# A change to a kernel

A Trainium2 kernel in raw Bass. Each change is traced through the code before it is run; then its result is given, and at the end why.

## The inputs

From the reference program:

~~~python
D_MODEL = 2048
BATCH = 1
SEQ = 256
DEPTH = 1
ATTN_WIDTH = D_MODEL // 2
CONV_WIDTH = D_MODEL - ATTN_WIDTH
D_MIX = ATTN_WIDTH + CONV_WIDTH
DIFF_HEAD_DIM = 64
N_DIFF_HEADS = ATTN_WIDTH // (2 * DIFF_HEAD_DIM)
CONV_KERNEL = 31
Q_BLOCK = 128
PEER_HEADS = 8
PEER_KEYS = 128
N_EXPERTS = PEER_KEYS * PEER_KEYS
PEER_TOPK = 16
PEER_KEY_DIM = 256
PEER_TOK_BLOCK = 64
EPS = 1e-6
IN_COLS = 3 * ATTN_WIDTH + 2 * CONV_WIDTH
kernel_name = "hybrid_diffattn_conformer_peer_block"
_drawn_inputs = setup_inputs
def setup_inputs(seed: int = 0) -> dict:
    key = jax.random.key(seed)
    ks = jax.random.split(key, 24)
    D = D_MODEL
    f32 = jnp.float32
    nrm = lambda k, shape, s: jax.random.normal(k, shape, f32) * s
    gain = lambda k, shape: 1.0 + nrm(k, shape, 0.05)
    return {
        "x": nrm(ks[0], (BATCH, SEQ, D), 1.0),
        "c": nrm(ks[1], (BATCH, D), 1.0),
        "w_ada": nrm(ks[2], (DEPTH, D, 6 * D), 0.2 * D ** -0.5),
        "b_ada": nrm(ks[3], (DEPTH, 6 * D), 0.01),
        "g_pre_mix": gain(ks[4], (DEPTH, D)),
        "g_post_mix": gain(ks[5], (DEPTH, D)),
        "g_pre_ffn": gain(ks[6], (DEPTH, D)),
        "g_post_ffn": gain(ks[7], (DEPTH, D)),
        "w_in": nrm(ks[8], (DEPTH, D, IN_COLS), D ** -0.5),
        "lambda_q1": nrm(ks[9], (DEPTH, DIFF_HEAD_DIM), 0.1),
        "lambda_k1": nrm(ks[10], (DEPTH, DIFF_HEAD_DIM), 0.1),
        "lambda_q2": nrm(ks[11], (DEPTH, DIFF_HEAD_DIM), 0.1),
        "lambda_k2": nrm(ks[12], (DEPTH, DIFF_HEAD_DIM), 0.1),
        "g_subln": gain(ks[13], (DEPTH, 2 * DIFF_HEAD_DIM)),
        "conv_w": nrm(ks[14], (DEPTH, CONV_KERNEL, CONV_WIDTH), CONV_KERNEL ** -0.5),
        "conv_b": nrm(ks[15], (DEPTH, CONV_WIDTH), 0.01),
        "conv_ln_g": gain(ks[16], (DEPTH, CONV_WIDTH)),
        "conv_ln_b": nrm(ks[17], (DEPTH, CONV_WIDTH), 0.01),
        "w_out": nrm(ks[18], (DEPTH, D_MIX, D), D_MIX ** -0.5),
        "peer_wq": nrm(ks[19], (DEPTH, D, PEER_HEADS * PEER_KEY_DIM), D ** -0.5),
        "peer_k1": nrm(ks[20], (DEPTH, PEER_KEYS, PEER_KEY_DIM // 2), (PEER_KEY_DIM // 2) ** -0.5),
        "peer_k2": nrm(ks[21], (DEPTH, PEER_KEYS, PEER_KEY_DIM // 2), (PEER_KEY_DIM // 2) ** -0.5),
        "peer_u": nrm(ks[22], (DEPTH, N_EXPERTS, D), D ** -0.5),
        "peer_v": nrm(ks[23], (DEPTH, N_EXPERTS, D), (PEER_HEADS * PEER_TOPK) ** -0.5),
    }
def setup_inputs(seed=0):
    import zlib
    import numpy as np
    out = dict(_drawn_inputs(seed))
    spreads = {}
    factors = {'g_pre_mix': 3.672,
     'g_post_mix': 4.355,
     'g_post_ffn': 8.0,
     'lambda_q1': 8.0,
     'lambda_k1': 8.0,
     'lambda_k2': 31.777,
     'g_subln': 5.113,
     'conv_b': 8.0,
     'conv_ln_g': 5.733,
     'conv_ln_b': 8.0,
     'lambda_q2': 2.778}
    for name, (base, spread) in spreads.items():
        noise = np.random.default_rng([zlib.crc32(name.encode()), seed]).standard_normal(out[name].shape)
        drawn = base * np.exp(spread * noise) if base else spread * noise
        out[name] = __import__('jax').numpy.asarray(drawn.astype(out[name].dtype))
    for name, factor in factors.items():
        out[name] = (out[name] * factor).astype(out[name].dtype)
    return out
~~~

## The kernel

This version passes the check below. Parts that the changes do not touch are left out, as marked.

~~~python
from contextlib import ExitStack
import math
import concourse.bass as bass
from concourse import mybir
P = 128
D = 2048
T = 256
KC = D // P
HEADS = 8
HEAD_DIM = 64
TAPS = 31
PAD = TAPS - 1
CONV_CHUNKS = 8
PEER_HEADS = 8
KEYS = 128
# ... lines 16 to 18 left out
SCALE = 1.0 / math.sqrt(HEAD_DIM)
# ... lines 20 to 23 left out
WIDE = 8
UNIT = 1024
UCH = UNIT // P
IN_BLOCKS = 40
BLOCKS = D // P
EXPERT_BLOCKS = KEYS
EARLY = 2 * 2 * PEER_HEADS
def at(i, step, first):
    return first if i is None else i * step + first
STEPS = {"w": 1, "p": 2, "a": 1}
class Phase:
    def __init__(self, before, n, pattern, group=None, row=0, ring=RAW):
        assert len(pattern) % ring == 0
        self.ring, self.before = ring, before
# ... lines 38 to 40 left out
        self.n, self.pattern, self.group, self.row = n, pattern, group, row
        self.u = before.u_end if before else 0
        self.first = {k: before.end[k] if before else 0 for k in "wpa"}
        self.per = len(pattern)
# ... lines 45 to 47 left out
        self.s, self.s_per, self.s_end = (x["w"] + x["p"] for x in (self.first, self.each, self.end))
        self.block = self.s // 2
# ... lines 50 to 57 left out
        ph = self.before
# ... lines 59 to 64 left out
    def done(self, j, i):
        kind = self.pattern[j]
# ... lines 67 to 69 left out
PH_SCALE = Phase(PH_SHIFT, KC // 4, "aaaaaaaa", 1, ring=WIDE)
PH_GLU = Phase(PH_SCALE, BLOCKS // 4, "ppaappaa", 2, ring=WIDE)
PH_CONV = Phase(PH_GLU, BLOCKS // 4, "ppaappaa", 2, PH_GLU.n * 2, WIDE)
PH_QKV = Phase(PH_CONV, (IN_BLOCKS - BLOCKS) // 6, 2 * "ppappapp", 3, ring=WIDE)
PH_ATT = Phase(PH_QKV, (KC - 2 * PH_QKV.n) // 2, "aaaa", 3, PH_QKV.n * 2)
PH_OUT = Phase(PH_ATT, BLOCKS // 2, "wwaawwaa", 4)
PH_WQ = Phase(PH_OUT, BLOCKS // 2, "wwww")
PH_EARLY = Phase(PH_WQ, EARLY // 2, "pppp")
PH_GATE = Phase(PH_EARLY, KC // 2, "wwawwawwawwa", 5)
PH_UP = Phase(PH_GATE, (EXPERT_BLOCKS - EARLY) // 2 - 2 * PH_GATE.n, "wwww")
PH_DOWN = Phase(PH_UP, EXPERT_BLOCKS // 2, "wwww")
# ... lines 81 to 89 left out
def build_block(nc, x, c, w_ada, b_ada, g_vecs, w_in, lambdas, g_subln, conv_w, conv_vecs,
                w_out, peer_wq, peer_keys, peer_u, peer_v, out):
    with ExitStack() as ctx:
        def sb(name, shape, dt=F32):
            return ctx.enter_context(nc.sbuf_tensor(name, shape, dt))
        def sem(name):
            return ctx.enter_context(nc.semaphore(name))
        big = sb("big", [P, KEYS * T])
        routed_v = big[:, :].rearrange("p (i t) -> p i t", t=T)
        routed_by_token = big[:, :].rearrange("p (i t) -> p t i", t=T)
# ... lines 100 to 107 left out
        xT = region(0, KC, T)
        hT = region(4096, KC, T)
        proj = region(8192, IN_BLOCKS, T)
        convT = region(8192, CONV_CHUNKS, T)
        conv_sq = region(10240, CONV_CHUNKS, T)
        mixT = region(8192, KC, T)
        squares = region(12288, KC, T)
        acc_even = region(18432, D)
        acc_odd = region(6144, D)
        head_row = region(20480, HEADS, P)
        head_col = region(21504, HEADS, HEADS)
# ... lines 119 to 125 left out
        conv_v = region(31864, 3, CONV_CHUNKS)
        lam_in = region(31888, 4, HEAD_DIM)
        stat = region(32144, 2, T)
        keysT = region(16384, 2, KEYS)
        rs = region(16640, T)
        o_sq = region(4096, HEADS, T)
        o_rs = region(31888, T)
# ... lines 133 to 158 left out
        ones = sb("ones", [P, P])
# ... lines 160 to 163 left out
        mod = sb("mod", [P, 6, KC])
# ... lines 165 to 167 left out
        sel_T = scratch[:, 0:3 * T].rearrange("p (a b) -> p a b", b=T)
        acc_last = scratch[:, 0:D]
        gel = sb("gel", [P, 2, T])
        def four_rows(v):
            return v.rearrange("p (t k) -> p t k", k=P)
        oh1 = (four_rows(raw[:, 2, 0:512]), four_rows(raw[:, 3, 0:512]), four_rows(scratch[:, 768:1280]),
# ... lines 174 to 179 stand in the diff
        sums = [tiny[:, 16:20], tiny[:, 20:24]]
        rcp = [tiny[:, 24:28], tiny[:, 28:32]]
        ps = ctx.enter_context(nc.psum_tensor("ps", [P, 8, 512], F32))
        x_saved = nc.dram_tensor("x_saved", (P, KC * T), F32, kind="Internal").ap()
        landed = [sem(f"landed{j}") for j in range(WIDE)]
        x_in, small_in = sem("x_in"), sem("small_in")
        hi_ready, lo_ready, split_used, ada_used = (sem("hi_ready"), sem("lo_ready"), sem("split_used"),
                                                    sem("ada_used"))
        lo_pool = sem("lo_pool")
        unit_done = {"w": lo_ready, "p": lo_pool, "a": ada_used}
        gemm_evac = sem("gemm_evac")
        consts, pool = sem("consts"), sem("pool")
        vec, s_first = sem("vec"), sem("s_first")
        sq_ready, ss_ready, var_ready, rs_ready = (sem("sq_ready"), sem("ss_ready"), sem("var_ready"),
                                                   sem("rs_ready"))
        silu_c, mod_sum, mod_ready = sem("silu_c"), sem("mod_sum"), sem("mod_ready")
        t_ready, h_hi, h_made, h_ready = sem("t_ready"), sem("h_hi"), sem("h_made"), sem("h_ready")
        glu_ready, tap = sem("glu_ready"), sem("tap")
        s_ready, s_read, neg_max, exp_done = sem("s_ready"), sem("s_read"), sem("neg_max"), sem("exp_done")
        a_ready, aT_ready, aT_copied = sem("a_ready"), sem("aT_ready"), sem("aT_copied")
        o_ready, o_copied, vt_ready, vt_copied = sem("o_ready"), sem("o_copied"), sem("vt_ready"), sem("vt_copied")
        lam_dots, lam_e = sem("lam_dots"), sem("lam_e")
        conv_stat = sem("conv_stat")
        conv_sq_ready, z_ready, y_ready = sem("conv_sq_ready"), sem("z_ready"), sem("y_ready")
# ... lines 204 to 209 stand in the diff
                                                                 sem("sel_ready"), sem("selT_ready"),
                                                                 sem("selT_copied"))
        oh_ready, gated_act, gated_pool, oh_used = (sem("oh_ready"), sem("gated_act"), sem("gated_pool"),
                                                    sem("oh_used"))
        w_evac, w_early, routed = sem("w_evac"), sem("w_early"), sem("routed")
        at_hi, at_lo, ff_copied, out_ready, out_done = (sem("at_hi"), sem("at_lo"), sem("ff_copied"),
                                                        sem("out_ready"), sem("out_done"))
        ada = w_ada.rearrange("(k p) n -> k p n", p=P)
        N_SMALL = 7
        block = ctx.enter_context(nc.Block())
        def low_part(engine, ph, j, i):
            s = ph.s + ph.nth(j)
            engine.wait_ge(hi_ready, at(i, ph.s_per, s + 1))
            steps = STEPS[ph.pattern[j]]
# ... lines 224 to 228 left out
        def _(sp):
            def slot_free(ph, j, i):
# ... lines 231 to 237 left out
                else:
                    before, place = ph, j - ph.ring + ph.per
                    steps = STEPS[ph.pattern[place]] * ph.each[ph.pattern[place]]
                    count = at(i, steps, ph.done(place, None) - steps)
                sp.wait_ge(unit_done[before.pattern[place]], count)
            def bring(ph, i, w, block0=0):
                for j, kind in enumerate(ph.pattern):
                    nth = ph.nth(j)
                    slot_free(ph, j, i)
                    per, src = (ph.each["a"], ada) if kind == "a" else (ph.s_per, w)
# ... lines 248 to 255 left out
                    if ph is PH_GATE and i is None and j in (2, 3):
                        sp.wait_ge(oh_used, T // 4)
                    sp.dma_start(ring[j % ph.ring], src).then_inc(landed[j % ph.ring], 16)
            for ph, w, block0 in ((PH_SHIFT, None, 0), (PH_SCALE, None, 0), (PH_GLU, w_in, 0),
                                  (PH_CONV, w_in, PH_CONV.block), (PH_QKV, w_in, BLOCKS), (PH_ATT, None, 0), (PH_OUT, w_out, 0),
                                  (PH_WQ, peer_wq, 0), (PH_EARLY, peer_u, 0), (PH_GATE, peer_u, EARLY),
                                  (PH_UP, peer_u, EARLY + 4 * PH_GATE.n), (PH_DOWN, peer_v, 0)):
                bring(ph, None, w, block0)
                with sp.Fori(1, ph.n) as i:
                    bring(ph, i, w, block0)
# ... lines 266 to 272 stand in the diff
        @block.gpsimd
        def _(gp):
            gp.memset(ones[:, :], 1.0).then_inc(consts, 1)
            gp.memset(ident[:, :], 0.0).then_inc(pool, 1)
            gp.wait_ge(pool, 1)
            gp.affine_select(out=ident[:, :], in_=ident[:, :], compare_op=ALU.not_equal, fill=1.0, base=0,
                             pattern=[[-1, P]], channel_multiplier=1).then_inc(consts, 1)
# ... lines 280 to 285 left out
            gp.wait_ge(pool, 3)
            gp.affine_select(out=distm[:, 0:128], in_=distm[:, 0:128], compare_op=ALU.is_ge, fill=FAR, base=0,
                             pattern=[[-1, 128]], channel_multiplier=1).then_inc(consts, 1)
            gp.affine_select(out=distm[:, 128:384], in_=distm[:, 128:384], compare_op=ALU.is_ge, fill=FAR,
                             base=128, pattern=[[-1, 256]], channel_multiplier=1).then_inc(consts, 1)
            gp.memset(head_row, 0.0).then_inc(pool, 1)
            gp.memset(head_col, 0.0).then_inc(pool, 1)
            gp.wait_ge(pool, 5)
            gp.affine_select(out=head_row, in_=head_row, compare_op=ALU.not_equal, fill=1.0, base=0,
                             pattern=[[-1, HEADS], [0, P]], channel_multiplier=1).then_inc(consts, 1)
# ... lines 296 to 313 stand in the diff
            act.dma_start(cT[:, :], c).then_inc(small_in, 16)
            act.dma_start(mod_b[:, :], b_ada).then_inc(small_in, 16)
            act.dma_start(gv[:, :, :], g_vecs).then_inc(small_in, 16)
            act.dma_start(gsub[:, :], g_subln).then_inc(small_in, 16)
            act.dma_start(conv_wt, conv_w).then_inc(small_in, 16)
            act.dma_start(conv_v, conv_vecs).then_inc(small_in, 16)
            act.dma_start(lam_in, lambdas.partition_broadcast(P)).then_inc(small_in, 16)
            act.wait_ge(small_in, 16 * N_SMALL)
            act.activation(cT[:, :], cT[:, :], ACT.Silu).then_inc(silu_c, 1)
            act.wait_ge(x_in, 16)
            act.activation(squares, xT, ACT.Square).then_inc(sq_ready, 1)
# ... lines 325 to 338 left out
            def hi(ph, j, i):
                s = ph.s + ph.nth(j)
                act.wait_ge(landed[j % ph.ring], ph.landed(j, i))
                if s >= 2 or i is not None:
                    act.wait_ge(split_used, at(i, ph.s_per, s - 1))
                act.activation(w_hi[:, s % 2, :], ring[j % ph.ring], ACT.Copy).then_inc(hi_ready, 1)
            def chunk(buf, b0, i, per):
                if i is None:
                    return buf[:, b0, :]
                return buf[:, bass.ds(i * per + b0, 1), :].rearrange("p o t -> p (o t)")
            def whole(b0, i, per):
                act.wait_ge(split_used, at(i, 2 * per, 2 * b0 + 2))
            def evac(buf, first_block):
                def put(b0, i, per):
                    whole(b0, i, per)
                    act.activation(chunk(buf, b0 - first_block, i, per), ps[:, b0 % 2, 0:T], ACT.Copy)\
                        .then_inc(gemm_evac, 1)
                return put
# ... lines 357 to 383 left out
            def exps(h):
                act.wait_ge(neg_max, h + 1)
                for m in range(2):
                    for qb, (a, b) in enumerate(((0, 128), (128, 384))):
                        done = act.activation(probs[:, h % 2, m, a:b], probs[:, h % 2, m, a:b], ACT.Exp,
                                              bias=mx[h % 2][:, 2 * m + qb:2 * m + qb + 1], scale=SCALE,
# ... lines 390 to 393 left out
            for h in range(HEADS):
# ... lines 395 to 397 left out
                act.activation(aT[:, h % 2, :], ps[:, 0, 0:384], ACT.Copy).then_inc(aT_copied, 1)
                act.wait_ge(o_ready, h + 1)
                act.activation(oT[:, h, :], ps[:, 1, 0:T], ACT.Copy).then_inc(o_copied, 1)
                if h + 2 < HEADS:
                    exps(h + 2)
                act.wait_ge(o_copied, h + 1)
                act.activation(o_sq[:, h, :], oT[:, h, :], ACT.Square).then_inc(o_sq_ready, 1)
# ... lines 405 to 435 stand in the diff
                    hi(PH_OUT, j, None)
            mix_out(PH_OUT.block, None, 1)
            run(PH_OUT, mix_out, start=1)
# ... lines 439 to 445 stand in the diff
            root(3)
            modulated(3, KC)
            to_q = evac(mixT, PH_WQ.block)
            run(PH_WQ, to_q, first=True)
            to_q(PH_EARLY.block - 1, None, 1)
            for n in range(8):
                act.wait_ge(sc_ready, n + 1)
                act.activation(s_all[:, 2 * n:2 * n + 2, :], ps[:, 2 + n % 2, :].rearrange("p (a b) -> p a b", a=2),
                               ACT.Copy).then_inc(sc_copied, 1)
            def gelu_stays(b0, i, per):
                whole(b0, i, per)
                act.activation(chunk(routed_v, b0 - B_UP, i, per), ps[:, b0 % 2, 0:T], ACT.Gelu)\
                    .then_inc(gemm_evac, 1)
            act.wait_ge(x2_saved, 16)
            run(PH_EARLY, gelu_stays, first=True)
            gelu_stays(PH_GATE.block - 1, None, 1)
            act.wait_ge(gate_in, 1)
# ... lines 463 to 477 stand in the diff
                    put_weights(None, j - 2)
                gated(None, j)
            with act.Fori(1, T // 16) as i:
# ... lines 481 to 485 left out
            def gelu(b0, i, per):
                whole(b0, i, per)
                rel = b0 - PH_GATE.block
                if rel >= 2 or i is not None:
                    act.wait_ge(routed, at(i, per, rel - 1))
                act.activation(gel[:, b0 % 2, :], ps[:, b0 % 2, 0:T], ACT.Gelu).then_inc(gemm_evac, 1)
            act.wait_ge(w_early, T // 4)
# ... lines 493 to 495 left out
            def down(i):
                for j in range(4):
                    if j % 2 == 0:
                        act.wait_ge(split_used, at(i, 4, PH_DOWN.s + j - 2))
                        act.activation(a_hi[:, j // 2, :], chunk(routed_v, j // 2, i, 2), ACT.Copy)\
# ... lines 501 to 521 stand in the diff
                for dc in range(KC):
                    done = pe.matmul(ps[:, 6, group * KC + dc:group * KC + dc + 1], acc[:, dc * P:(dc + 1) * P],
                                     ones[:, 0:1], start=True, stop=True)
                done.then_inc(mod_sum, 1)
            def product(ph, n, i, chunks=None):
                b = ph.block + n
                if b >= 2 or i is not None:
                    pe.wait_ge(gemm_evac, at(i, ph.s_per // 2, b - 1))
                for half in range(2):
                    place = ph.halves(n)[half]
                    steps = STEPS[ph.pattern[place]]
                    for k in range(UCH):
                        kc = half * UCH + k
# ... lines 535 to 564 left out
            def scores(h):
# ... lines 566 to 568 left out
                for m in range(2):
                    r = slice(64 * m, 64 * m + 64)
                    bank = 2 + 2 * (h % 2) + m
# ... lines 572 to 584 left out
                done.then_inc(vt_ready, 1)
            def over_channels(src, ready):
                pe.wait_ge(*ready)
                for ch in range(CONV_CHUNKS):
# ... lines 589 to 594 stand in the diff
                if h >= 1:
                    pe.wait_ge(aT_copied, h)
                for j in range(3):
                    done = pe.transpose(ps[:, 0, j * P:(j + 1) * P], probs[:, h % 2, 0, j * P:(j + 1) * P],
# ... lines 599 to 606 left out
                pe.matmul(ps[:, 1, 128:256], v_tok[:, 2 * h, :], aT[:, h % 2, 128:256], start=True, stop=False)
                pe.matmul(ps[:, 1, 128:256], v_tok[:, 2 * h + 1, :], aT[:, h % 2, 256:384], start=False,
                          stop=True).then_inc(o_ready, 1)
                if h == 0:
# ... lines 611 to 626 stand in the diff
                                 o_rs[0:HEADS, :], start=True, stop=True)
                if h % 2:
                    done.then_inc(o_spread, 1)
            def mix_sum(b, i):
                pe.wait_ge(sq_ready, at(i, 2, b + 2))
# ... lines 632 to 663 left out
                    done = pe.transpose(ps[:, 2 + n // 2, (n % 2) * T + tt * P:(n % 2) * T + (tt + 1) * P],
                                        flat[:, tt * P:(tt + 1) * P], ident[:, :])
            done.then_inc(selT_ready, 1)
            def weights(i, j):
# ... lines 668 to 674 stand in the diff
                done.then_inc(oh_used, 1)
            pe.wait_ge(selT_copied, 1)
            for j in range(4):
                weights(None, j)
            with pe.Fori(1, T // 16) as i:
# ... lines 680 to 685 left out
            def down(i):
                for j in range(4):
                    blk = j // 2
                    if j % 2 == 0:
                        pe.wait_ge(at_lo, at(i, 2, blk + 1))
                    pe.wait_ge(lo_ready, PH_DOWN.done(j, i))
                    for k in range(UCH):
                        dt = (j % 2) * UCH + k
                        for n, (w, a) in enumerate(((w_hi, a_hi), (w_hi, a_lo), (w_lo, a_hi))):
                            done = pe.matmul(ps[:, dt // 2, (dt % 2) * T:(dt % 2 + 1) * T],
                                             w[:, j % 2, k * P:(k + 1) * P], a[:, blk, :],
                                             start=i is None and blk == 0 and n == 0 and dt % 2 == 0,
                                             stop=False, skip_group_check=True)
                    done.then_inc(split_used, 1)
            pe.wait_ge(gemm_evac, B_END)
            pe.wait_ge(mod_ready, 4)
# ... lines 702 to 709 stand in the diff
            def link(ins):
                count[0] += 1
                ins.then_inc(vec, 1)
                dve.wait_ge(vec, count[0])
            def bcast_t(v, n=KC):
                return v[:, None, :].to_broadcast([P, n, T])
            def inverse_variance(bank, n, dst, done):
                link(dve.tensor_scalar(dst, bank, 1.0 / n, EPS, ALU.mult, ALU.add))
                dve.reciprocal(dst, dst).then_inc(done, 1)
            dve.wait_ge(small_in, 16 * N_SMALL)
# ... lines 720 to 727 left out
            def ada_step(ph, j, i, acc):
                nth, unit = ph.nth(j), ring[j % ph.ring]
                dve.wait_ge(landed[j % ph.ring], ph.landed(j, i))
                dst = acc[:, (nth % 2) * UNIT:(nth % 2 + 1) * UNIT]
                if i is None and ph.row == 0 and nth < 2:
                    dve.tensor_scalar(dst, unit, cT[:, 0:1], None, ALU.mult).then_inc(ada_used, 1)
                    return
                dve.wait_ge(ada_used, at(i, ph.each["a"], ph.first["a"] + nth - 1))
                kc = at(i, ph.each["a"] // 2, ph.row + nth // 2)
                dve.scalar_tensor_tensor(dst, unit, cT[:, bass.ds(kc, 1)], dst, ALU.mult, ALU.add)\
                    .then_inc(ada_used, 1)
            def sums_of(ph, acc):
                for j in range(ph.per):
                    ada_step(ph, j, None, acc)
                with dve.Fori(1, ph.n) as i:
                    for j in range(ph.per):
# ... lines 744 to 749 stand in the diff
                link(dve.tensor_tensor(mod[:, a:b, :], ps[:, 6, a * KC:b * KC].rearrange("p (a b) -> p a b", b=KC),
                                       mod_b[:, a * KC:b * KC].rearrange("p (a b) -> p a b", b=KC), ALU.add))
            def scaled(group, g):
                dve.scalar_tensor_tensor(mod[:, group, :], mod[:, group, :], 1.0, gv[:, g, :], ALU.add, ALU.mult)\
                    .then_inc(mod_ready, 1)
            def modulated(scale, n_t, n_h):
                def t(kc):
                    dve.scalar_tensor_tensor(hT[:, kc, :], xT[:, kc, :], mod[:, scale, kc:kc + 1], rs, ALU.mult,
                                             ALU.mult).then_inc(t_ready, 1)
                for kc in range(3):
                    t(kc)
                for kc in range(KC):
                    dve.wait_ge(h_made, n_t + kc + 1)
# ... lines 763 to 768 left out
            inverse_variance(ps[:, 7, 0:T], D, rs, var_ready)
            sums_of(PH_SCALE, acc_odd)
            mod_add(0, 2, mod_sum, 2)
            scaled(1, 0)
# ... lines 773 to 780 stand in the diff
                        ada_step(ph, j, i, acc)
            def glu(first, i):
                dve.wait_ge(gemm_evac, at(i, 2, 2 * first + 2))
                pair = [proj[:, bass.ds(at(i, 2, 2 * first + k), 1), :].rearrange("p o t -> p (o t)")
                        for k in range(2)]
                dst = upad[:, bass.ds(at(i, 1, first), 1), PAD:PAD + T].rearrange("p o t -> p (o t)")
                dve.tensor_tensor(dst, pair[0], pair[1], ALU.mult).then_inc(glu_ready, 1)
# ... lines 788 to 813 left out
            with dve.Fori(1, PH_CONV.n) as i:
                mixed(PH_CONV, i, acc_even)
                glu(PH_GLU.n - 1, i)
# ... lines 817 to 825 stand in the diff
                    if kind == "a":
                        ada_step(PH_QKV, j, i, acc_odd)
                    for step in steps[j * len(steps) // PH_QKV.per:(j + 1) * len(steps) // PH_QKV.per]:
# ... lines 829 to 831 left out
            dve.wait_ge(glu_ready, CONV_CHUNKS)
            with dve.Fori(1, PH_QKV.n) as i:
                qkv(i)
            def head_scores(h):
# ... lines 836 to 838 left out
                for m in range(2):
                    done = dve.scalar_tensor_tensor(probs[:, h % 2, m, :], distm, -SLOPES[h] / SCALE,
# ... lines 841 to 850 left out
            def head_combine(h):
# ... lines 852 to 858 left out
                for qb, (a, b) in enumerate(((0, 128), (128, 384))):
                    done = dve.scalar_tensor_tensor(p[:, 0, a:b], p[:, 0, a:b], r[:, qb:qb + 1], p[:, 1, a:b],
# ... lines 861 to 870 left out
            for h in range(HEADS):
                head_combine(h)
                for j in range(3 * h, min(3 * h + 3, PH_ATT.n * PH_ATT.per)):
                    ada_step(PH_ATT, j % PH_ATT.per, j // PH_ATT.per, acc_odd)
                if h + 2 < HEADS:
                    head_scores(h + 2)
                if h == 1:
# ... lines 878 to 888 stand in the diff
                dve.wait_ge(h_hi, KC + n + 1)
                dve.tensor_tensor(a_lo[:, 2 * n:2 * n + 2, :], src, a_hi[:, 2 * n:2 * n + 2, :].bitcast(F32),
# ... lines 891 to 896 stand in the diff
                dve.scalar_tensor_tensor(two, two, gsub[:, 0:1], ps[:, 2 + n, :], ALU.mult, ALU.mult)\
                    .then_inc(y_ready, 1)
# ... lines 899 to 905 stand in the diff
            scaled(4, 2)
# ... lines 907 to 924 stand in the diff
                    lo(PH_WQ, j, i)
            base = count[0]
            with dve.Fori(0, 2 * PEER_HEADS) as r:
                step = [0]
# ... lines 929 to 987 left out
            dve.tensor_copy(sel_T[:, 2, :], ps[:, 3, 0:T]).then_inc(selT_copied, 1)
            dve.wait_ge(selT_copied, 1)
            def one_hots(i, j):
                if i is not None:
                    dve.wait_ge(oh_used, at(i, 4, j - 3))
                for which, rows in enumerate((oh1, oh2)):
                    d = dve.tensor_tensor(rows[j], iota[:, None, :].to_broadcast([P, 4, P]),
# ... lines 995 to 1016 stand in the diff
                dst = routed_v[:, b, :] if i is None else \
                    routed_v[:, bass.ds(i * per + b, 1), :].rearrange("p o t -> p (o t)")
                dve.tensor_tensor(dst, dst, gel[:, b0 % 2, :], ALU.mult).then_inc(routed, 1)
            def up_body(ph, i, first=False):
                for j, kind in enumerate(ph.pattern):
# ... lines 1022 to 1034 left out
            dve.tensor_tensor(mod[:, 5, :], mod[:, 5, :], gv[:, 3, :], ALU.mult).then_inc(mod_ready, 1)
            route(B_END - 1, None, 1)
            def down(i):
                for j in range(4):
                    if j % 2 == 0:
                        src = routed_v[:, j // 2, :] if i is None else \
                            routed_v[:, bass.ds(i * 2 + j // 2, 1), :].rearrange("p o t -> p (o t)")
                        dve.wait_ge(at_hi, at(i, 2, j // 2 + 1))
# ... lines 1043 to 1067 stand in the diff
           peer_k2, peer_u, peer_v):
    import numpy as np
    import concourse.bacc as bacc
    from concourse.bass_utils import run_bass_kernel_spmd
# ... lines 1072 to 1106 left out
~~~

## The check

Each version is built for the chip and then run in the instruction-level simulator with its race detector on. The run must end, and the outputs must be finite and agree with the reference within bounds. A version can fail by a data race, a semaphore race, a deadlock, NaN or inf, wrong values, a read of memory that it has not written, or a refusal by the build. The simulator fills memory that was never written with NaN and refuses most reads of bytes that still belong to an earlier tile.

## Change 1, to the kernel above

~~~diff
--- before.py
+++ after.py
@@ -174,6 +174,7 @@
                four_rows(scratch[:, 1792:2304]))
         oh2 = (four_rows(raw[:, 2, 512:1024]), four_rows(raw[:, 3, 512:1024]), four_rows(scratch[:, 1280:1792]),
                four_rows(gel[:, :, :].rearrange("p a b -> p (a b)")))
+        early_w = sb("early_w", [P, 2, 4, EARLY])
         tiny = sb("tiny", [P, 32])
         lam_sum, lam_exp, neg_lam = tiny[:, 0:2], tiny[:, 2:4], tiny[:, 4:5]
         mx = [tiny[:, 8:12], tiny[:, 12:16]]
@@ -204,6 +205,7 @@
         o_sq_ready, o_ss, o_var = sem("o_sq_ready"), sem("o_ss"), sem("o_var")
         o_root, o_spread = sem("o_root"), sem("o_spread")
         conv_var, conv_rs, conv_n = sem("conv_var"), sem("conv_rs"), sem("conv_n")
+        x2_pool, out_pool = sem("x2_pool"), sem("out_pool")
         x2_ready, x2_saved, x2_back = sem("x2_ready"), sem("x2_saved"), sem("x2_back")
         sc_ready, sc_copied = sem("sc_ready"), sem("sc_copied")
         gate_in, gate_exp, sel_ready, selT_ready, selT_copied = (sem("gate_in"), sem("gate_exp"),
@@ -266,7 +268,10 @@
             sp.wait_ge(at_lo, EXPERT_BLOCKS)
             sp.dma_start(xT.rearrange("p a b -> p (a b)"), x_saved).then_inc(x2_back, 16)
             for q in range(4):
-                sp.wait_ge(out_ready, q + 1)
+                if q < 3:
+                    sp.wait_ge(out_ready, q + 1)
+                else:
+                    sp.wait_ge(out_pool, 1)
                 sp.dma_start(out[:, q * 1024:(q + 1) * 1024],
                              mixT[:, 4 * q:4 * q + 4, :].rearrange("p a b -> p (a b)")).then_inc(out_done, 16)
             sp.wait_ge(out_done, 64)
@@ -296,18 +301,46 @@
             gp.affine_select(out=head_col, in_=head_col, compare_op=ALU.not_equal, fill=1.0, base=0,
                              pattern=[[1, HEADS], [-1, HEADS]], channel_multiplier=0).then_inc(consts, 1)
             gp.memset(upad[:, :, 0:PAD], 0.0).then_inc(consts, 1)
-            for ph in (PH_GLU, PH_CONV, PH_QKV, PH_EARLY):
+            def low_parts(ph):
                 with gp.Fori(0, ph.n) as i:
                     for j, kind in enumerate(ph.pattern):
                         if kind == "p":
                             low_part(gp, ph, j, i)
+            def last_quarter(dst, norm, done):
+                last = slice(KC - 4, KC)
+                gp.wait_ge(rs_ready, norm)
+                gp.tensor_tensor(mixT[:, last, :], mixT[:, last, :], rs[:, None, :].to_broadcast([P, 4, T]),
+                                 ALU.mult).then_inc(pool, 1)
+                gp.wait_ge(pool, 6 if norm == 2 else 7)
+                gp.tensor_tensor(dst[:, last, :], mixT[:, last, :], xT[:, last, :], ALU.add).then_inc(done, 1)
+            for ph in (PH_GLU, PH_CONV, PH_QKV):
+                low_parts(ph)
+            gp.wait_ge(gemm_evac, PH_WQ.block)
+            last_quarter(xT, 2, x2_pool)
+            low_parts(PH_EARLY)
+            def gated(i, j):
+                gp.wait_ge(oh_ready, at(i, 4, j + 1))
+                gp.tensor_tensor(oh2[j][:, 1:4, :], oh2[j][:, 1:4, :],
+                                 sel_T[:, 2, bass.ds(at(i, 16, 4 * j + 1), 3)].unsqueeze(2)
+                                 .to_broadcast([P, 3, P]), ALU.mult).then_inc(gated_pool, 1)
+            def meet_early(i, j):
+                gp.wait_ge(w_evac, at(i, 4, j + 1))
+                dst = routed_by_token[:, bass.ds(at(i, 16, 4 * j), 4), 0:EARLY]
+                gp.tensor_tensor(dst, dst, early_w[:, j % 2], ALU.mult).then_inc(w_early, 1)
             gp.wait_ge(selT_copied, 1)
-            with gp.Fori(0, T // 16) as i:
+            for j in range(4):
+                gated(None, j)
+                if j >= 2:
+                    meet_early(None, j - 2)
+            with gp.Fori(1, T // 16) as i:
                 for j in range(4):
-                    gp.wait_ge(oh_ready, i * 4 + (j + 1))
-                    gp.tensor_tensor(oh2[j][:, 2:4, :], oh2[j][:, 2:4, :],
-                                     sel_T[:, 2, bass.ds(i * 16 + (4 * j + 2), 2)].unsqueeze(2)
-                                     .to_broadcast([P, 2, P]), ALU.mult).then_inc(gated_pool, 1)
+                    gated(i, j)
+                    meet_early(i, j - 2)
+            meet_early(None, T // 4 - 2)
+            meet_early(None, T // 4 - 1)
+            gp.wait_ge(ff_copied, 8)
+            gp.wait_ge(x2_back, 16)
+            last_quarter(mixT, 4, out_pool)
         @block.scalar
         def _(act):
             act.dma_start(xT.rearrange("p a b -> p (a b)"), x).then_inc(x_in, 16)
@@ -405,31 +438,35 @@
                 if h == 2:
                     act.wait_ge(conv_stat, 1)
                     act.activation(conv_sq, convT, ACT.Square).then_inc(conv_sq_ready, 1)
-            act.dma_start(keysT[:, 0, :], peer_keys[0]).then_inc(small_in, 16)
-            act.dma_start(keysT[:, 1, :], peer_keys[1]).then_inc(small_in, 16)
-            act.wait_ge(conv_var, 1)
-            act.activation(stat[:, 1, :], stat[:, 1, :], ACT.Sqrt).then_inc(conv_rs, 1)
-            act.wait_ge(conv_n, 1)
-            for ch in range(CONV_CHUNKS):
-                act.activation(convT[:, ch, :], convT[:, ch, :], ACT.Silu, bias=conv_v[:, 2, ch:ch + 1],
-                               scale=conv_v[:, 1, ch:ch + 1]).then_inc(z_ready, 1)
-            act.wait_ge(o_var, 1)
-            act.activation(o_rs[0:HEADS, :], o_rs[0:HEADS, :], ACT.Sqrt).then_inc(o_root, 1)
+                if h == 5:
+                    act.wait_ge(conv_var, 1)
+                    act.activation(stat[:, 1, :], stat[:, 1, :], ACT.Sqrt).then_inc(conv_rs, 1)
+                if h == 6:
+                    act.wait_ge(conv_n, 1)
+                    for ch in range(CONV_CHUNKS):
+                        act.activation(convT[:, ch, :], convT[:, ch, :], ACT.Silu, bias=conv_v[:, 2, ch:ch + 1],
+                                       scale=conv_v[:, 1, ch:ch + 1]).then_inc(z_ready, 1)
             for n in range(4):
                 act.wait_ge(z_ready, 2 * n + 2)
                 act.activation(a_hi[:, 2 * n:2 * n + 2, :], convT[:, 2 * n:2 * n + 2, :], ACT.Copy).then_inc(h_hi, 1)
+            act.wait_ge(o_var, 1)
+            act.activation(o_rs[0:HEADS, :], o_rs[0:HEADS, :], ACT.Sqrt).then_inc(o_root, 1)
+            for j in range(2):
+                hi(PH_OUT, j, None)
             for n in range(4):
                 act.wait_ge(y_ready, n + 1)
                 act.activation(a_hi[:, 8 + 2 * n:10 + 2 * n, :], oT[:, 2 * n:2 * n + 2, :], ACT.Copy)\
                     .then_inc(h_hi, 1)
-            mix_evac = evac(mixT, PH_OUT.block)
+            act.dma_start(keysT[:, 0, :], peer_keys[0]).then_inc(small_in, 16)
+            act.dma_start(keysT[:, 1, :], peer_keys[1]).then_inc(small_in, 16)
             def mix_out(b0, i, per):
-                mix_evac(b0, i, per)
-                act.wait_ge(gemm_evac, at(i, per, b0 + 1))
-                act.activation(chunk(squares, b0 - PH_OUT.block, i, per),
-                               chunk(mixT, b0 - PH_OUT.block, i, per), ACT.Square).then_inc(sq_ready, 1)
-            for j in range(2):
-                hi(PH_OUT, j, None)
+                whole(b0, i, per)
+                b = b0 - PH_OUT.block
+                gate = mod[:, 2, bass.ds(at(i, per, b), 1)]
+                act.activation(chunk(mixT, b, i, per), ps[:, b0 % 2, 0:T], ACT.Copy, scale=gate)\
+                    .then_inc(gemm_evac, 1)
+                act.activation(chunk(squares, b, i, per), ps[:, b0 % 2, 0:T], ACT.Square).then_inc(sq_ready, 1)
+            act.wait_ge(mod_ready, 2)
             act.wait_ge(h_ready, KC + 8)
             for j in range(2, PH_OUT.per):
                 if PH_OUT.pattern[j] == "w":
@@ -439,7 +476,10 @@
             mix_out(PH_WQ.block - 1, None, 1)
             root(2)
             for q in range(4):
-                act.wait_ge(x2_ready, q + 1)
+                if q < 3:
+                    act.wait_ge(x2_ready, q + 1)
+                else:
+                    act.wait_ge(x2_pool, 1)
                 act.activation(squares[:, 4 * q:4 * q + 4, :], xT[:, 4 * q:4 * q + 4, :], ACT.Square)\
                     .then_inc(sq_ready, 1)
             act.dma_start(x_saved, xT.rearrange("p a b -> p (a b)")).then_inc(x2_saved, 16)
@@ -463,15 +503,15 @@
             act.activation(gates, gates, ACT.Exp).then_inc(gate_exp, 1)
             def gated(i, j):
                 act.wait_ge(oh_ready, at(i, 4, j + 1))
-                for t in range(2):
-                    d = act.activation(oh2[j][:, t, :], oh2[j][:, t, :], ACT.Copy,
-                                       scale=sel_T[:, 2, bass.ds(at(i, 16, 4 * j + t), 1)])
-                d.then_inc(gated_act, 1)
+                act.activation(oh2[j][:, 0, :], oh2[j][:, 0, :], ACT.Copy,
+                               scale=sel_T[:, 2, bass.ds(at(i, 16, 4 * j), 1)]).then_inc(gated_act, 1)
             def put_weights(i, j):
                 act.wait_ge(oh_used, at(i, 4, j + 1))
-                act.activation(routed_by_token[:, bass.ds(at(i, 16, 4 * j), 4), EARLY:],
-                               ps[:, 2 + j % 4, :].rearrange("p (a b) -> p a b", a=4)[:, :, EARLY:], ACT.Copy)\
-                    .then_inc(w_evac, 1)
+                bank = ps[:, 2 + j % 4, :].rearrange("p (a b) -> p a b", a=4)
+                act.activation(routed_by_token[:, bass.ds(at(i, 16, 4 * j), 4), EARLY:], bank[:, :, EARLY:], ACT.Copy)
+                if i is not None or j >= 2:
+                    act.wait_ge(w_early, at(i, 4, j - 1))
+                act.activation(early_w[:, j % 2], bank[:, :, 0:EARLY], ACT.Copy).then_inc(w_evac, 1)
             act.wait_ge(selT_copied, 1)
             for j in range(4):
                 if j >= 2:
@@ -501,21 +541,22 @@
                             .then_inc(at_hi, 1)
                     hi(PH_DOWN, j, i)
             act.wait_ge(split_used, PH_DOWN.s)
+            down(None)
             act.wait_ge(routed, EXPERT_BLOCKS - EARLY)
-            down(None)
             with act.Fori(1, PH_DOWN.n) as i:
                 down(i)
             for n in range(8):
                 act.wait_ge(ff_copied, n + 1)
-                act.activation(squares[:, 2 * n:2 * n + 2, :], mixT[:, 2 * n:2 * n + 2, :], ACT.Square)\
+                act.activation(squares[:, 2 * n:2 * n + 2, :].rearrange("p a b -> p (a b)"), ps[:, n, :], ACT.Square)\
                     .then_inc(sq_ready, 1)
             root(4)
         @block.tensor
         def _(pe):
-            def sum_squares(counts):
+            def sum_squares(counts, bank=7):
                 for kc in range(KC):
                     pe.wait_ge(sq_ready, counts[kc])
-                    done = pe.matmul(ps[:, 7, 0:T], ones[:, :], squares[:, kc, :], start=kc == 0, stop=kc == KC - 1)
+                    done = pe.matmul(ps[:, bank, 0:T], ones[:, :], squares[:, kc, :], start=kc == 0,
+                                     stop=kc == KC - 1)
                 done.then_inc(ss_ready, 1)
             def modulation(group):
                 acc = (acc_even, acc_odd, acc_even, acc_odd, acc_even, acc_last)[group]
@@ -589,6 +630,10 @@
                     done = pe.matmul(ps[:, 7, 0:T], ones[:, :], src[:, ch, :], start=ch == 0,
                                      stop=ch == CONV_CHUNKS - 1)
                 done.then_inc(ss_ready, 1)
+            def head_squares(h):
+                pe.wait_ge(o_sq_ready, h + 1)
+                return pe.matmul(ps[0:HEADS, 7, 0:T], head_col[:, h, :], o_sq[:, h, :], start=h == 0,
+                                 stop=h == HEADS - 1)
             for h in range(HEADS):
                 pe.wait_ge(a_ready, h + 1)
                 pe.wait_ge(vt_copied, 4)
@@ -611,16 +656,17 @@
                     over_channels(convT, (tap, TAPS * CONV_CHUNKS))
                 if h == 3:
                     over_channels(conv_sq, (conv_sq_ready, 1))
+                if h == 5:
+                    pe.wait_ge(conv_var, 1)
+                    for g in range(4):
+                        head_squares(g)
+                if h >= 5:
+                    head_squares(h - 1)
                 if h == 6:
                     pe.wait_ge(mod_ready, 2)
                     pe.wait_ge(ada_used, PH_ATT.end["a"])
                     modulation(3)
-            pe.wait_ge(conv_var, 1)
-            for h in range(HEADS):
-                pe.wait_ge(o_sq_ready, h + 1)
-                done = pe.matmul(ps[0:HEADS, 7, 0:T], head_col[:, h, :], o_sq[:, h, :], start=h == 0,
-                                 stop=h == HEADS - 1)
-            done.then_inc(o_ss, 1)
+            head_squares(HEADS - 1).then_inc(o_ss, 1)
             pe.wait_ge(o_root, 1)
             for h in range(HEADS):
                 done = pe.matmul(ps[:, 2 + h // 2, (h % 2) * T:(h % 2 + 1) * T], head_row[0:HEADS, h, :],
@@ -668,7 +714,7 @@
                 pe.wait_ge(gated_act, at(i, 4, j + 1))
                 pe.wait_ge(gated_pool, at(i, 4, j + 1))
                 if i is not None:
-                    pe.wait_ge(w_early, at(i, 4, j - 3))
+                    pe.wait_ge(w_evac, at(i, 4, j - 3))
                 for t in range(4):
                     done = pe.matmul(ps[:, 2 + j, t * P:(t + 1) * P], oh2[j][:, t, :], oh1[j][:, t, :],
                                      start=True, stop=True)
@@ -702,8 +748,7 @@
             down(None)
             with pe.Fori(1, PH_DOWN.n) as i:
                 down(i)
-            pe.wait_ge(ff_copied, 8)
-            sum_squares([KC + 6 + kc // 2 for kc in range(KC)])
+            sum_squares([KC + 6 + kc // 2 for kc in range(KC)], bank=0)
         @block.vector
         def _(dve):
             count = [0]
@@ -744,6 +789,11 @@
                         ada_step(ph, j, i, acc)
             def lo(ph, j, i):
                 low_part(dve, ph, j, i)
+            def residual(dst, done):
+                for q in range(3):
+                    s = slice(4 * q, 4 * q + 4)
+                    link(dve.tensor_tensor(mixT[:, s, :], mixT[:, s, :], bcast_t(rs, 4), ALU.mult))
+                    dve.tensor_tensor(dst[:, s, :], mixT[:, s, :], xT[:, s, :], ALU.add).then_inc(done, 1)
             def mod_add(a, b, *ready):
                 if ready:
                     dve.wait_ge(*ready)
@@ -773,8 +823,8 @@
             dve.wait_ge(mod_ready, 1)
             dve.wait_ge(rs_ready, 1)
             modulated(1, 0, 0)
-            def mixed(ph, i, acc):
-                for j, kind in enumerate(ph.pattern):
+            def mixed(ph, i, acc, skip=0):
+                for j, kind in enumerate(ph.pattern[skip:], skip):
                     if kind == "w":
                         lo(ph, j, i)
                     if kind == "a":
@@ -817,9 +867,10 @@
                 for k in range(10):
                     conv_tap(0, i * 10 + (k - 9), i * 10 + (k - 9))
             def qkv(i):
-                chunks = (1,) if i is None else (i * 2, i * 2 + 1)
-                steps = [(ch, k, at(i, 2 * TAPS, k + (TAPS if i is None else n * TAPS)))
-                         for n, ch in enumerate(chunks) for k in range(TAPS)]
+                if i is None:
+                    steps = [(1, k, TAPS + k) for k in range(TAPS)]
+                else:
+                    steps = [(i * 2 + n, k, i * (2 * TAPS) + (2 * k + n - 1)) for k in range(TAPS) for n in range(2)]
                 for j, kind in enumerate(PH_QKV.pattern):
                     if kind == "w":
                         lo(PH_QKV, j, i)
@@ -878,11 +929,12 @@
                     dve.wait_ge(ss_ready, 2)
                     link(dve.tensor_scalar(stat[:, 0, :], ps[:, 7, 0:T], 1.0 / (P * CONV_CHUNKS), None, ALU.mult))
                     dve.tensor_tensor(convT, convT, bcast_t(stat[:, 0, :], 8), ALU.subtract).then_inc(conv_stat, 1)
-                if h == 5:
+                if h == 4:
                     dve.wait_ge(ss_ready, 3)
                     inverse_variance(ps[:, 7, 0:T], P * CONV_CHUNKS, stat[:, 1, :], conv_var)
-            dve.wait_ge(conv_rs, 1)
-            dve.tensor_tensor(convT, convT, bcast_t(stat[:, 1, :], 8), ALU.mult).then_inc(conv_n, 1)
+                if h == 5:
+                    dve.wait_ge(conv_rs, 1)
+                    dve.tensor_tensor(convT, convT, bcast_t(stat[:, 1, :], 8), ALU.mult).then_inc(conv_n, 1)
             dve.wait_ge(o_ss, 1)
             inverse_variance(ps[0:HEADS, 7, 0:T], P, o_rs[0:HEADS, :], o_var)
             def low_of(n, src):
@@ -891,6 +943,8 @@
                                   ALU.subtract).then_inc(h_ready, 1)
             for n in range(4):
                 low_of(n, convT[:, 2 * n:2 * n + 2, :])
+            for j in range(2):
+                lo(PH_OUT, j, None)
             for n in range(4):
                 dve.wait_ge(o_spread, n + 1)
                 two = oT[:, 2 * n:2 * n + 2, :].rearrange("p a b -> p (a b)")
@@ -899,7 +953,7 @@
             for n in range(4):
                 dve.wait_ge(y_ready, n + 1)
                 low_of(4 + n, oT[:, 2 * n:2 * n + 2, :])
-            mixed(PH_OUT, None, acc_even)
+            mixed(PH_OUT, None, acc_even, skip=2)
             with dve.Fori(1, PH_OUT.n) as i:
                 mixed(PH_OUT, i, acc_even)
             mod_add(3, 5, mod_sum, 5)
@@ -907,18 +961,14 @@
             dve.wait_ge(ss_ready, 4)
             inverse_variance(ps[:, 7, 0:T], D, rs, var_ready)
             dve.wait_ge(rs_ready, 2)
-            for q in range(4):
-                for kc in range(4 * q, 4 * q + 4):
-                    done = dve.scalar_tensor_tensor(mixT[:, kc, :], mixT[:, kc, :], mod[:, 2, kc:kc + 1], rs,
-                                                    ALU.mult, ALU.mult)
-                link(done)
-                s = slice(4 * q, 4 * q + 4)
-                dve.tensor_tensor(xT[:, s, :], xT[:, s, :], mixT[:, s, :], ALU.add).then_inc(x2_ready, 1)
+            dve.wait_ge(gemm_evac, PH_WQ.block)
+            residual(xT, x2_ready)
             dve.wait_ge(ss_ready, 5)
             inverse_variance(ps[:, 7, 0:T], D, rs, var_ready)
             dve.wait_ge(rs_ready, 3)
             dve.wait_ge(mod_ready, 3)
-            dve.wait_ge(x2_ready, 4)
+            dve.wait_ge(x2_ready, 3)
+            dve.wait_ge(x2_pool, 1)
             modulated(4, KC, KC + 8)
             with dve.Fori(0, PH_WQ.n) as i:
                 for j in range(4):
@@ -995,22 +1045,12 @@
                                           sel_T[:, which, bass.ds(at(i, 16, 4 * j), 4)].unsqueeze(2)
                                           .to_broadcast([P, 4, P]), ALU.is_equal)
                 d.then_inc(oh_ready, 1)
-            def meet_early(i, j):
-                dve.wait_ge(w_evac, at(i, 4, j + 1))
-                dst = routed_by_token[:, bass.ds(at(i, 16, 4 * j), 4), 0:EARLY]
-                dve.tensor_tensor(dst, dst, ps[:, 2 + j % 4, :].rearrange("p (a b) -> p a b", a=4)[:, :, 0:EARLY],
-                                  ALU.mult).then_inc(w_early, 1)
             dve.wait_ge(gemm_evac, PH_GATE.block)
             for j in range(4):
                 one_hots(None, j)
-                if j >= 2:
-                    meet_early(None, j - 2)
             with dve.Fori(1, T // 16) as i:
                 for j in range(4):
                     one_hots(i, j)
-                    meet_early(i, j - 2)
-            meet_early(None, T // 4 - 2)
-            meet_early(None, T // 4 - 1)
             def route(b0, i, per):
                 dve.wait_ge(gemm_evac, at(i, per, b0 + 1))
                 b = b0 - B_UP
@@ -1043,25 +1083,20 @@
                         dve.tensor_tensor(a_lo[:, j // 2, :], src, a_hi[:, j // 2, :].bitcast(F32), ALU.subtract)\
                             .then_inc(at_lo, 1)
                     lo(PH_DOWN, j, i)
-            dve.wait_ge(routed, EXPERT_BLOCKS - EARLY)
             down(None)
             with dve.Fori(1, PH_DOWN.n) as i:
                 down(i)
-            dve.wait_ge(split_used, PH_DOWN.s_end)
             for n in range(8):
-                dve.tensor_copy(mixT[:, 2 * n:2 * n + 2, :], ps[:, n, :].rearrange("p (a b) -> p a b", a=2))\
-                    .then_inc(ff_copied, 1)
+                dve.wait_ge(split_used, PH_DOWN.s_end - (n < 4))
+                for kc in (2 * n, 2 * n + 1):
+                    d = dve.tensor_scalar(mixT[:, kc, :], ps[:, n, (kc % 2) * T:(kc % 2 + 1) * T],
+                                          mod[:, 5, kc:kc + 1], None, ALU.mult)
+                d.then_inc(ff_copied, 1)
             dve.wait_ge(ss_ready, 6)
-            inverse_variance(ps[:, 7, 0:T], D, rs, var_ready)
+            inverse_variance(ps[:, 0, 0:T], D, rs, var_ready)
             dve.wait_ge(rs_ready, 4)
             dve.wait_ge(x2_back, 16)
-            for q in range(4):
-                for kc in range(4 * q, 4 * q + 4):
-                    d = dve.scalar_tensor_tensor(mixT[:, kc, :], mixT[:, kc, :], mod[:, 5, kc:kc + 1], rs,
-                                                 ALU.mult, ALU.mult)
-                link(d)
-                s = slice(4 * q, 4 * q + 4)
-                dve.tensor_tensor(mixT[:, s, :], mixT[:, s, :], xT[:, s, :], ALU.add).then_inc(out_ready, 1)
+            residual(mixT, out_ready)
 CHAIN_STEPS = 14
 def kernel(x, c, w_ada, b_ada, g_pre_mix, g_post_mix, g_pre_ffn, g_post_ffn, w_in, lambda_q1, lambda_k1,
            lambda_q2, lambda_k2, g_subln, conv_w, conv_b, conv_ln_g, conv_ln_b, w_out, peer_wq, peer_k1,
~~~

### Trace

1. Hunks in order.
 - `early_w` [P,2,4,32] F32, 1024 bytes per partition.
 - Semaphores `x2_pool`, `out_pool`.
 - SP's fourth output waits `out_pool`.
 - Pool: `last_quarter` twice, `gated` on rows 1:4, `meet_early`.
 - ACT attention tail: conv square root at h=5, Silu at h=6, two `hi(PH_OUT)` earlier, `keysT` DMAs later.
 - `mix_out`: gated Copy and Square, both from PSUM banks 0/1.
 - ACT: x2 waits, one gated row, `put_weights` filling `early_w`, `down(None)` before the `routed` wait, final squares from PSUM.
 - PE: `head_squares` spread over h, `weights` waits `w_evac`, final sum in bank 0.
 - DVE: `residual` over three quarters, interleaved conv taps, conv steps at h=4/5, `skip=2`, `meet_early` gone, PSUM evacuation with `mod[:,5]`.

2. Space and names. The growth is 1 KiB, and several allocations are in left-out lines, so no total can be formed. Only ACT writes `early_w` and only Pool reads it. Both new semaphores are created before use.

3. Pool counts. The setup ends at `pool` = 5. `last_quarter(xT, 2, ...)` makes 6 and waits 6; the second makes 7 and waits 7. Each multiply is therefore complete before its add. The first call waits `gemm_evac` PH_WQ.block, the count after the last mix Copy, and `rs_ready` 2. Could DVE rewrite `rs` under it? That rewrite waits `ss_ready` 5, which needs ACT squares issued behind `x2_pool` 1. Closed.

4. `residual` covers chunks 0:12 and Pool covers 12:16. `x2_ready` reaches 3; ACT asks for 1, 2, 3 and then `x2_pool`, and DVE for 3 and then `x2_pool`. The save DMA comes after all four. `to_q` overwrites `mixT` only behind those waits. At the end, Pool waits `ff_copied` 8, `x2_back` 16 and `rs_ready` 4, and SP waits `out_pool` 1. `link` uses the Python count, so three links instead of four stay consistent.

5. `mix_out` raises `gemm_evac` on the Copy, and Square then reads the same bank. Can PE overwrite it? Product b waits only `gemm_evac` b-1, so for block b0+2 this alone does not cover Square(b0). PE also waits `lo_ready` of that product's unit, which follows `hi_ready` of b0+2. The prologue runs the first trip's `hi` calls (blocks 0 and 1), then `mix_out(PH_OUT.block, None, 1)`. `run(..., start=1)` lags by one block, as the trailing `mix_out(PH_WQ.block - 1, ...)` confirms. Square(b0) thus precedes hi(b0+2) on ACT, a strict FIFO. For b0=0, block 2's hi is in trip 1, after it. The body of `run` is left out, but a lag of one block is what its ends require. `mix_sum` also waits `sq_ready` b+2, and its call position is left out.

6. Values of the mix: the old code squared the ungated value and multiplied by `mod[:,2]` and `rs`. The new code squares ungated PSUM and multiplies by the gate in the Copy, then by `rs`: the same product. `act.wait_ge(mod_ready, 2)` precedes the gate read. The scale slice is [P,1].

7. Attention waits.
 - PE h=3 gives `ss_ready` 3; DVE h=4 gives `conv_var`; ACT h=5 gives `conv_rs`; DVE h=5 gives `conv_n`; ACT h=6 gives `z_ready`.
 - Is there a cycle? ACT h=5 needs `neg_max` 8, raised by `head_scores(7)` before DVE's h=5 tail. DVE's h=4 tail needs PE h=3, whose `a_ready` 4 is past. PE h=5 needs `a_ready` 6, raised before DVE's h=5 tail. No cycle.
 - `head_squares`: g=0..3, then 4 at h=5, 5 at h=6, 6 at h=7, and 7 after. At h=5, `o_sq_ready` 5 comes from ACT's h=4.

8. Bank 7 in that span: `conv_var` follows DVE's read of it. The other matmuls between g=0 and g=7 use banks 0, 1 and 6, so the g=0 start flag and its bits survive until g=7. The skill's PSUM page ties clearing to the same bank and quadrant.

9. Early `hi(PH_OUT, 0..1)`: ACT needs `o_var`, which DVE posts before `low_of`. DVE's `lo` needs these two `hi`. ACT then waits `y_ready`, which DVE issues after its two `lo`. Both sides use the order 0, 1 and resume at 2. `mix_out` still waits `h_ready` KC+8 before `mixT` covers `convT`. The keys DMA only moves later.

10. Taps. For i=1, chunks 2 and 3 have counts 62+2k+n-1. Tap (k,n) has index 62+2k+n, and its predecessor (k-1,n) completes at 62+2k+n-1. For k=5, n=1 the predecessor index is 71 and the wait is 72: exact. At i=3 the last index is 186+61=247, total 248 = TAPS*8. Trip None is unchanged. `conv_tap` itself is left out.

11. Expert weights. Step k of `put_weights` fills slot k%2 after `w_early` k-1, so `meet_early(k-2)` is done. At i=1, j=-2: k=2, wait 1. At k=62: wait 61. Negative j gives `(-2)%2`=0 and bank 2+2=4, matching k=2. PE waits `w_evac` 4i+j-3, hence step k-4 left the bank; the second ACT read carries the increment behind the first. Pool counts 2+60+2=64, matching T//4.

12. Could Pool and ACT lock there? `put_weights(k)` needs `meet_early(k-2)`, which follows Pool `gated(k)` and needs `w_evac` k-1 from the earlier `put_weights(k-2)`. Pool `gated(k)` needs `oh_ready` k+1, and DVE needs `oh_used` k-3. All point backwards. Row splits are 0 and 1:4; columns split at EARLY. Pool touches no PSUM.

13. Removing `meet_early` from DVE removes its `w_evac` 64 wait before `acc_last` overwrites `sel_T` and the one-hots in scratch. Pattern "wwa" puts the first such write at j=2, behind `landed[2]`. SP issued that load after `sp.wait_ge(oh_used, T // 4)`, and 64 matmul groups imply all gating reads finished. This risky one closes.

14. Down. ACT's `down(None)` reads blocks 0 and 1, both early, after `w_early` 64. Later trips sit behind `routed` 96. DVE's reads follow `at_hi`, which carries that order. The operand slots are free by `split_used` PH_DOWN.s.

15. Final evacuation. The last but one unit completes banks 0-3, so s_end-1 suffices for n<4, and n>=4 waits s_end. PE meanwhile writes 4-7. ACT reads bank n after `ff_copied` n+1 while DVE is on n+1. `sq_ready` is 1+16+4=21, so PE's first wait, 22, means both readers have left bank 0 before it is overwritten. `mod[:,5]` is ordered by PE's `mod_ready` 4 wait. `mixT` blocks 32-47 were consumed long before.

16. Weighing: no fault stands. The riskiest new access is Square's second read of banks 0/1 after `gemm_evac`, closed by PE's `lo_ready` wait behind ACT's later `hi`. What remains open is the unseen SBUF total and the body of `run`. The forecast is a pass.

Verdict before the run: it passes the check (chance of passing: 85 in 100).

### Result

The version passed the check.

## Why change 1 passed

A near version failed with a data race:

~~~text
PsumBankConflict: PSUM bank conflict (core 0): PE WRITE(ps) and the earlier Activation READ(ps) both use PSUM bank 7, partitions 0-31, and nothing orders them: the earlier instruction is Activation instruction #1369 and engine PE is only synchronized with Activation instructions through #1362.
Prior Instruction I-2668 : ACT Activation wait:S[ff_copied]>=8 out=[dt.float32@big_set+15872:[[32768, 128], [1, 512]]] in=[dt.float32@ps_set+3584:[[4096, 128], [1, 512]], 0, 1, 0] func=ActivationFunctionType.Square  update:S[sq_ready]++1
[cut]
~~~

From that version to this one:

~~~diff
--- before.py
+++ after.py
@@ -553,8 +553,9 @@
         @block.tensor
         def _(pe):
-            def sum_squares(counts):
+            def sum_squares(counts, bank=7):
                 for kc in range(KC):
                     pe.wait_ge(sq_ready, counts[kc])
-                    done = pe.matmul(ps[:, 7, 0:T], ones[:, :], squares[:, kc, :], start=kc == 0, stop=kc == KC - 1)
+                    done = pe.matmul(ps[:, bank, 0:T], ones[:, :], squares[:, kc, :], start=kc == 0,
+                                     stop=kc == KC - 1)
                 done.then_inc(ss_ready, 1)
             def modulation(group):
@@ -748,6 +749,5 @@
             with pe.Fori(1, PH_DOWN.n) as i:
                 down(i)
-            pe.wait_ge(ff_copied, 8)
-            sum_squares([KC + 6 + kc // 2 for kc in range(KC)])
+            sum_squares([KC + 6 + kc // 2 for kc in range(KC)], bank=0)
         @block.vector
         def _(dve):
@@ -1094,5 +1094,5 @@
                 d.then_inc(ff_copied, 1)
             dve.wait_ge(ss_ready, 6)
-            inverse_variance(ps[:, 7, 0:T], D, rs, var_ready)
+            inverse_variance(ps[:, 0, 0:T], D, rs, var_ready)
             dve.wait_ge(rs_ready, 4)
             dve.wait_ge(x2_back, 16)
~~~

The easiest place to break is the final sum of squares. The change drops `pe.wait_ge(ff_copied, 8)` and lets ACT square `ps[:, n, :]` directly from PSUM. PE's first matmul then waits only `sq_ready` 22, that is 1 + 16 + 4 earlier squares plus the one for n = 0.

That count proves one thing: ACT has finished reading bank 0. That Square had waited `ff_copied` 1, so DVE has left bank 0 too. `bank=0` therefore writes the only bank whose readers are known to be done, and later matmuls stay in it. DVE's `inverse_variance(ps[:, 0, 0:T], ...)` reads the sum there after `ss_ready` 6.

The near version kept bank 7. Its message shows exactly this: the prior read is the Square that waits `S[ff_copied]>=8`, which is n = 7, Activation #1369, while PE is ordered only through #1362, seven instructions earlier and so the n = 0 Square.

The evacuation itself is also ordered. `PH_DOWN.s_end - (n < 4)` releases banks 0-3 while PE's last unit writes banks 4-7. The code and message fix the missing order; the PSUM page of the Trainium skill says two engines on one bank and quadrant at once raise an error on the chip. The near version on a chip: not run.

The trace in hindsight. The forecast was right. Step 15 decided it: it counted `sq_ready` to 21 and saw that a wait for 22 means both readers have left bank 0. Step 16 instead ranked the second read of banks 0/1 in `mix_out` as riskiest; the near version's run points to the final sum. Step 5 rested on the left-out body of `run` and the left-out call of `mix_sum`, step 10 on `conv_tap`, and step 2 left the SBUF total open. The pass settles the space question for this build and shows no race found in those places in the simulator; it settles nothing about the chip.

To carry over. When a reduction starts on PE while other engines are still evacuating PSUM, check that the waits PE has passed by its first matmul cover every reader of the bank it writes, and count which bank those waits actually release.
